# A change to a kernel

A Trainium2 kernel in Tile. Each change is traced through the code before it is run; then its result is given, and at the end why.

## The inputs

From the reference program:

~~~python
D_MODEL = 1024
BATCH = 1
SEQ = 1024
DEPTH = 1
DEC_BATCH = 1
DEC_SEQ = 256
PAST_LEN = 128
D_PLE = 256
D_CONV = D_MODEL // 2
D_RWKV = D_MODEL // 2
HEAD_SIZE = 64
N_HEADS = D_RWKV // HEAD_SIZE
LORA_W = 64
LORA_A = 64
LORA_G = 128
D_FF = 11 * D_MODEL // 4
NORM_EPS = 1e-6
GN_EPS = HEAD_SIZE * 1e-5
IN_SIZES = (D_CONV, D_CONV, D_CONV, D_RWKV, D_RWKV, D_RWKV,
            LORA_W + LORA_A, LORA_W + LORA_A, LORA_G, D_MODEL, D_MODEL)
IN_COLS = sum(IN_SIZES)
kernel_name = 'hybrid_bidir_conv_rwkv7_encoder'
_drawn_inputs = setup_inputs
def setup_inputs(seed: int = 0) -> dict:
    key = jax.random.key(seed)
    ks = iter(jax.random.split(key, 48))
    L = DEPTH
    def nrm(shape, scale):
        return scale * jax.random.normal(next(ks), shape, jnp.float32)
    def gain(shape):
        return 1.0 + nrm(shape, 0.05)
    return {
        'x_prompt': nrm((BATCH, SEQ, D_MODEL), 1.0),
        'x_sample': nrm((DEC_BATCH, DEC_SEQ, D_MODEL), 1.0),
        'p_prompt': nrm((DEPTH, BATCH, SEQ, D_PLE), 1.0),
        'p_sample': nrm((DEPTH, DEC_BATCH, DEC_SEQ, D_PLE), 1.0),
        'norm_mix_pre': gain((L, D_MODEL)),
        'norm_mix_post': gain((L, D_MODEL)),
        'norm_ffn_pre': gain((L, D_MODEL)),
        'norm_ffn_post': gain((L, D_MODEL)),
        'norm_ple_post': gain((L, D_MODEL)),
        'w_in': nrm((L, D_MODEL, IN_COLS), D_MODEL ** -0.5),
        'conv_w': nrm((L, 3, D_CONV), 3 ** -0.5),
        'conv_b': nrm((L, D_CONV), 0.02),
        'w_branch_a': nrm((L, D_CONV, D_MODEL), D_CONV ** -0.5),
        'shift_mu': jax.random.uniform(next(ks), (L, 2, LORA_W + LORA_A), jnp.float32, 0.2, 0.8),
        'decay_w0': -3.0 + nrm((L, 2, D_RWKV), 1.5),
        'decay_w2': nrm((L, 2, LORA_W, D_RWKV), 0.1),
        'iclr_a0': nrm((L, 2, D_RWKV), 0.5),
        'iclr_a2': nrm((L, 2, LORA_A, D_RWKV), LORA_A ** -0.5),
        'gate_g2': nrm((L, LORA_G, D_RWKV), LORA_G ** -0.5),
        'k_k': 0.85 + nrm((L, D_RWKV), 0.05),
        'k_a': 1.0 + nrm((L, D_RWKV), 0.05),
        'r_k': nrm((L, N_HEADS, HEAD_SIZE), 0.1),
        'gn_w': gain((L, D_RWKV)),
        'gn_b': nrm((L, D_RWKV), 0.02),
        'w_branch_b': nrm((L, D_RWKV, D_MODEL), D_RWKV ** -0.5),
        'w_out': nrm((L, D_MODEL, D_MODEL), D_MODEL ** -0.5),
        'w_up': nrm((L, D_MODEL, 2 * D_FF), D_MODEL ** -0.5),
        'ffn_conv_w': nrm((L, 3, 2 * D_FF), 3 ** -0.5),
        'ffn_conv_b': nrm((L, 2 * D_FF), 0.02),
        'w_down': nrm((L, D_FF, D_MODEL), D_FF ** -0.5),
        'w_ple': nrm((L, D_PLE, D_MODEL), D_PLE ** -0.5),
        'w_ple_gate': nrm((L, D_MODEL, D_MODEL), D_MODEL ** -0.5),
    }
def setup_inputs(seed=0):
    import zlib
    import numpy as np
    out = dict(_drawn_inputs(seed))
    spreads = {}
    factors = {'conv_b': 4.466,
     'decay_w2': 3.699,
     'k_k': 3.633,
     'k_a': 3.395,
     'gn_w': 3.322,
     'gn_b': 8.0,
     'ffn_conv_b': 3.845}
    for name, (base, spread) in spreads.items():
        noise = np.random.default_rng([zlib.crc32(name.encode()), seed]).standard_normal(out[name].shape)
        drawn = base * np.exp(spread * noise) if base else spread * noise
        out[name] = __import__('jax').numpy.asarray(drawn.astype(out[name].dtype))
    for name, factor in factors.items():
        out[name] = (out[name] * factor).astype(out[name].dtype)
    return out
~~~

## The kernel

This version passes the check below. Parts that the changes do not touch are left out, as marked.

~~~python
import numpy as np
import concourse.bass as bass
import concourse.tile as tile
from concourse import mybir
F32 = mybir.dt.float32
F32R = mybir.dt.float32r
AF = mybir.ActivationFunctionType
ALU = mybir.AluOpType
PSUM = bass.MemoryType.PSUM
DRAM = bass.MemoryType.DRAM
D = 1024
T = 1280
NT = 10
NCH = 20
DC = 512
# ... lines 16 to 20 left out
OFF = dict(hc=0, b=512, c=1024, r=1536, k=2048, v=2560, zf=3072, zb=3200, gd=3328,
# ... lines 22 to 51 left out
class B:
    def __init__(self, tc, I, O):
        self.tc, self.nc, self.I, self.O = tc, tc.nc, I, O
    def sb(self, pool, shape, dt=F32, tag=None, bufs=None):
        kw = {} if bufs is None else dict(bufs=bufs)
        return pool.tile(shape, dt, name=tag, tag=tag, **kw)
    def split(self, x, hi, lo, lo_eng=None, hi_eng=None):
        nc = self.nc
        (hi_eng or nc.scalar).copy(hi, x)
        (lo_eng or nc.vector).tensor_tensor(lo, x, hi.bitcast(F32), ALU.subtract)
    def weight(self, pool, src, tag, bufs, lo_eng=None, raws=2, dma=None):
        nc = self.nc
        K, M = src.shape
        kt = K // 128
        raw = self.sb(pool, [128, kt, M], F32, "raw", raws)
        lo = self.sb(pool, [128, kt, M], F32R, tag + "l", bufs)
        hi = self.sb(pool, [128, kt, M], F32R, tag + "h", bufs)
# ... lines 69 to 84 left out
    def newton(self, pool, ms, s, n, tag, V, R=None):
# ... lines 86 to 101 left out
def build(tc, I, O, dbg=None, upto=99):
    b = B(tc, I, O)
    nc = tc.nc
    sb = b.sb
    V, A, G, PE, SP = nc.vector, nc.scalar, nc.gpsimd, nc.tensor, nc.sync
# ... lines 107 to 110 left out
    def to_in(d, nm, hp, t, w=128):
# ... lines 112 to 151 left out
    bon = sb(cp, [128, NT, 8], F32, "bon")
# ... lines 153 to 161 left out
    PE, V, A, G, SP = (Pin(e) for e in free)
# ... lines 163 to 175 left out
        PE.matmul(out, sh, mh, start=k == 0, stop=False)
        PE.matmul(out, sh, ml, start=False, stop=False)
        PE.matmul(out, sl, mh, start=False, stop=k == last)
    sides = []
# ... lines 180 to 182 left out
    def run_side(n=1000, qs=(soon, sides)):
        for q in qs:
            while q and n > 0:
                q.pop(0)()
                n -= 1
    class Block:
# ... lines 189 to 195 left out
        def split(self, _):
            self.w = sb(wp, [128, 8, 128], F32R, "wh", 2), sb(wp, [128, 8, 128], F32R, "wl", 2)
            A.copy(self.w[0], self.raw)
            yield
            self.low.tensor_tensor(self.w[1], self.raw, self.w[0].bitcast(F32), ALU.subtract)
# ... lines 201 to 212 left out
    class Pair:
# ... lines 214 to 218 left out
        def split(self, p):
            return self.blocks[p].split(0)
# ... lines 221 to 232 left out
    class VBlock:
# ... lines 234 to 236 left out
        def load(self, kb):
            src = I["w_in"][0, :, OFF["v"]:OFF["v"] + DC].rearrange("(k p) (h q v) -> q k p h v", p=128, q=2, v=64)[self.par]
# ... lines 239 to 242 left out
        def split(self, kb):
            if kb == 0:
                hi, lo = sb(wp, [128, 4, 256], F32R, "wh", 2), sb(wp, [128, 4, 256], F32R, "wl", 2)
            elif self.par == 0:
                hi, lo = sb(wq, [128, 4, 256], F32R, "cvy"), sb(wq, [128, 4, 256], F32R, "cvp")
            else:
                hl = sb(wk, [128, 2, 4, 256], F32R, "ZL2")
                hi, lo = hl[:, 0], hl[:, 1]
            A.copy(hi, self.raw[kb])
            yield
            V.tensor_tensor(lo, self.raw[kb], hi.bitcast(F32), ALU.subtract)
            self.w.append((hi, lo))
# ... lines 255 to 435 left out
        raw, hi, lo = S1["lw", d], sb(p1b, [128, 2, DC], F32R, f"lw{d}h"), sb(p1b, [128, DC], F32R, f"lw{d}l")
# ... lines 437 to 439 left out
    def lora(d, hp, which):
# ... lines 441 to 448 left out
        if which == 0:
            L = sb(p1, [128, NCH, 65], F32, "o5", 4)
# ... lines 451 to 471 left out
    def conv(i):
        def begin_hc():
            cv["p"] = sb(wq, [128, 1284], F32, "cvp")
            for c in (0, 1025, 1026, 1283):
                G.memset(cv["p"][:, c:c + 1], 0.0)
# ... lines 477 to 486 left out
        def ev_b(ps, t0, n, po):
            run_side(3, (soon,))
# ... lines 489 to 499 left out
    for hp in range(4):
# ... lines 501 to 512 left out
    class Branch:
# ... lines 514 to 516 left out
        def load(self, _):
            self.raw = sb(wp, [128, 4, 128], F32, "raw", 2)
            SP.dma_start(self.raw, I[("w_branch_a", "w_branch_b")[self.which]][0, :, self.j * 128:(self.j + 1) * 128].rearrange("(k p) m -> p k m", p=128))
        def split(self, _):
            self.w = sb(wp, [128, 4, 128], F32R, "wh", 2), sb(wp, [128, 4, 128], F32R, "wl", 2)
            A.copy(self.w[0], self.raw)
            yield
            V.tensor_tensor(self.w[1], self.raw, self.w[0].bitcast(F32), ALU.subtract)
# ... lines 525 to 530 left out
        def units(self):
            (hi, lo), th, j = self.w, self.th, self.j
            for q, (t0, n) in enumerate(TTS):
                xh, xl = br[self.which][q]
                ps = sb(pmm, [128, 512], F32, "mm")[:, 0:n]
                for k in range(4):
                    mm3(ps, (hi[:, k, :], lo[:, k, :]), (xh[:, k, :], xl[:, k, :]), k, 3)
                    yield n / 512 * 0.65
# ... lines 539 to 547 left out
            else:
                run_side()
# ... lines 550 to 553 left out
    class Out:
# ... lines 555 to 557 left out
        def load(self, p):
            raw = sb(wp, [128, 2, 512], F32, "raw", 2)
            SP.dma_start(raw, I["w_out"][0, p * 256:p * 256 + 256, self.h * 512:self.h * 512 + 512].rearrange("(k p) m -> p k m", p=128))
            self.raw.append(raw)
        def split(self, p):
            if p % 2 == 0:
                tg = ("yc", "ob")[self.h] + str(p // 2)
                br["wo", self.h, p // 2] = sb(ab, [128, 4, 512], F32R, tg + "h"), sb(ab, [128, 4, 512], F32R, tg + "l")
            hi, lo = (t[:, 2 * (p % 2):2 * (p % 2) + 2, :] for t in br["wo", self.h, p // 2])
            A.copy(hi, self.raw[p])
            yield
            V.tensor_tensor(lo, self.raw[p], hi.bitcast(F32), ALU.subtract)
        def units(self):
            for i in self.tiles:
                for h in ((self.h,) if self.parts else (0, 1)):
                    yield from half_out(i, h)
                    t = turns[i][h] if i in turns else None
                    if t is not None:
                        yield from to_u2(t)
    HALF = 3
    turns = {4: (None, 0), 5: (1, None), 6: (2, 3), 8: (4, 5), 9: (6, 7)}
    def half_out(i, h):
# ... lines 580 to 583 left out
        for k in range(8):
            hi, lo = br["wo", h, k // 4]
            mm3(ps, (MG[q][:, k, 0, tk], MG[q][:, k, 1, tk]), (hi[:, k % 4, :], lo[:, k % 4, :]), k, 7)
            yield 0.65
# ... lines 588 to 594 left out
        A.activation(ps, ps, AF.Square, accum_out=br["ss", i][:, h:h + 1])
# ... lines 596 to 600 left out
    def x1(i):
        xs, S = xss[i], {}
# ... lines 603 to 605 left out
        def squares(nm, src):
            S[nm] = sb(wg, [128, 1], F32, nm + "ss", 2)
            A.activation(xs, src, AF.Square, accum_out=S[nm])
# ... lines 609 to 613 left out
        def scaled(nm, src, g):
            rs = b.newton(wg, *S[nm], 1, nm, V)
            V.scalar_tensor_tensor(xs, src, rs, g, ALU.mult, ALU.mult)
# ... lines 617 to 619 left out
        def load():
            if i + 2 < NT:
# ... lines 622 to 628 left out
    def to_u2(i):
        while ("x1", i) not in br:
            run_side(1)
        if i < 3:
            t = sb(wp, [128, 2, 4, 128], F32, "wl" if i < 2 else "wh", 2)
            U2[i] = t[:, 0], t[:, 1]
        elif i == 3:
            U2[i] = [sb(wg, [128, 4, 128], F32, nm) for nm in ("gnw", "gnb")]
        for j in range(2):
            ps = sb(pmm, [128, 4, 128], F32, "mm")
            for k in range(4):
                PE.transpose(ps[:, k, :], xss[i][:, (4 * j + k) * 128:(4 * j + k + 1) * 128], ident)
                yield 0.11
            if i < 4:
                t = U2[i][j]
            elif i < 8:
                t = sb(wq, [128, 4, 128], F32, "gth", 2)
            else:
                t = last[:, 4 * j:4 * j + 4, (i - 8) * 128:(i - 7) * 128]
            (A.copy if j else V.tensor_copy)(t, ps)
            if 3 < i < 8:
                SP.dma_start(d_u2[j * 512:(j + 1) * 512, (i - 4) * 128:(i - 3) * 128].rearrange("(k p) t -> p k t", p=128), t)
        if i == 0:
            Bt["a"] = sb(ga, [128, 4, 2, 4, 4, 64], F32R, "MG0")
        if i < 4:
            fs = sums(lambda q, h: Bt[AT[q][0]][:, AT[q][1], h, :, i:i + 1], i, 1, *(halves_of(t) for t in U2[i]))
            side(fs[0:7])
            build.extend(fs[7:])
    halves_of = lambda t: t.rearrange("p k (n h t) -> p k n h t", h=2, t=64)
    build, Bt = [], {}
    AT = {0: ("a", 0), 1: ("a", 1), 5: ("a", 2), 3: ("a", 3), 4: ("b", 0), 2: ("b", 1), 6: ("b", 2)}
    def sums(dst, i, n, t1, t2):
# ... lines 661 to 665 left out
        def split(q, x):
            def f():
                A.copy(dst(q, 0), x)
                flush()
                prev.append(lambda: V.tensor_tensor(dst(q, 1), x, dst(q, 0).bitcast(F32), ALU.subtract))
            return f
# ... lines 672 to 679 left out
        return [split(0, b11), split(1, b21), split(5, b22), split(3, b12), flush, mix, store,
                split(4, b12), split(2, b22), split(6, b21), flush]
# ... lines 682 to 689 left out
    for i in range(HALF, NT):
        items.append(Out(1, (i,), 0))
# ... lines 692 to 698 left out
    PC, at = {}, 0
    X0 = {}
    def load_x0(i):
        if i < NT:
            X0[i] = sb(wq, [128, D], F32, "cvy") if i == 4 else sb(p0, [128, D], F32, "x", 5)
            SP.dma_start(X0[i], tok("x", i))
    def stats(i):
        if i < NT:
# ... lines 707 to 709 left out
            G.tensor_scalar(ms, ss, 1.0 / D, 1e-6, ALU.mult, ALU.add)
    def root(i):
        if i < NT:
            s = S1["s", i] = sb(p0, [128, 1], F32, "s", 3)
            A.activation(s, S1["ms", i], AF.Sqrt)
            S1["rs", i] = b.newton(p0, S1["ms", i], s, 1, f"n0{i % 3}", V if i == 0 else G, V)
    def scale(i):
        if i < NT:
# ... lines 718 to 720 left out
    SP.dma_start(cst[:, 0:128], I["consts"][:, 0:128])
    SP.dma_start(gmix, I["norm_mix_pre"].broadcast_to((128, D)))
# ... lines 723 to 728 left out
    G.memset(warm, 1.0)
# ... lines 730 to 741 left out
    for i in range(NT):
# ... lines 743 to 745 left out
        if i == 2:
            SP.dma_start(cst[:, 128:], I["consts"][:, 128:C_EARLY])
            for name, n in (("conv_w", 12), ("conv_b", 4), ("shift_mu", 2), ("decay_w0", 8),
                            ("iclr_a0", 8), ("k_k", 4), ("k_a", 4), ("r_k", 4)):
                ap = I[name]
                flat = ap.rearrange({2: "a b -> (a b)", 3: "a b c -> (a b c)"}[len(ap.shape)])
                SP.dma_start(prow[at:at + n, :], flat.rearrange("(r p) -> r p", p=128))
                PC[name] = at
                at += n
            pc = lambda name, i: pcol[:, PC[name] + i:PC[name] + i + 1]
        scale(i + 1)
        pss = []
        for j in range(2):
            ps = sb(pt, [128, 4, 128], F32, "tp")
            for k in range(4):
                PE.transpose(ps[:, k, :], S1["xs", i][:, (4 * j + k) * 128:(4 * j + k + 1) * 128], ident)
            uh = U[:, 4 * j:4 * j + 4, 0, i * 128:(i + 1) * 128]
            A.copy(uh, ps)
            pss.append((ps, uh))
        for j, (ps, uh) in enumerate(pss):
# ... lines 766 to 768 left out
        if i in (2, 3):
            for _ in fill.split_next():
                pass
        if i == 6:
            ps = sb(pt, [128, 4, 128], F32, "tp")
            PE.transpose(ps[:, 0, 0:at], prow[0:at, :], ident[0:at, 0:at])
            V.tensor_copy(pcol[:, 0:at], ps[:, 0, 0:at])
# ... lines 776 to 778 left out
        if i == 6:
            raw = sb(p0, [128, DC], F32, "sm", 1)
            for par in range(2):
                SP.dma_start(raw[:, par * 256:(par + 1) * 256].rearrange("p (h v) -> p h v", v=64),
                             I["gate_g2"][0].rearrange("k (h p v) -> p k h v", p=2, v=64)[par])
# ... lines 784 to 792 left out
    SP.dma_start(cs1, I["consts"][:, C_SCAN:C_BO])
    SP.dma_start(blocks, I["consts"][:, C_BO:C_WI])
# ... lines 795 to 797 left out
    def mix(n, jobs, lead=0.0, used=0.0):
        go(lead)
        run_side()
# ... lines 801 to 813 left out
    js = [lambda i=i: g_out(i) for i in range(NT)]
# ... lines 815 to 817 left out
    for hp in range(4):
# ... lines 819 to 829 left out
    for i in (0, 4, 8):
        bonus_t(i, min(4, NT - i))
        go(0.4)
    run_side()
    close(p1b, p1, psm, pt)
    pg = pool("pg", 4, PSUM)
    pa = pool("pa", 1, PSUM)
    wg = pool("wg", 1, side="right")
    wk = pool("wk", 1, side="right")
    LS = [sb(wk, [128, 3, 8, 64], F32, f"LS{i}") for i in range(3)]
    ZL = {}
    MT = [sb(wk, [128, 8, 64], F32, f"MT{i}") for i in range(2)]
# ... lines 842 to 846 left out
    halves = [slice(0, 64), slice(64, 128)]
    def load_x(n):
# ... lines 849 to 852 left out
        for src, x in ((d_in[d], slice(0, 386)), (d_kr, slice(386, 642))):
            SP.dma_start(st[n]["X"][:, :, x], src[:, g, :].rearrange("(h p) x -> p h x", p=128))
    def load_v(n):
# ... lines 856 to 858 left out
        SV = st[n]["SV"] = sb(wk, [128, 2, 2, 4, 64], F32, "SV", 2)
        if n in (0, 8, 10, 18):
            for par in range(2):
                V.memset(SV[halves[par], chunks(n)[0], par], 0.0)
        for par in range(2):
            SP.dma_start(SV[halves[1 - par], :, par].rearrange("t c h v -> t c (h v)"), vv(d_v, g, par))
    def a_prep(n):
# ... lines 866 to 868 left out
        S = st[n]
        ld = {nm: S["X"][:, :, lo:hi].rearrange("p h (c t) -> p h c t", c=2) for nm, (lo, hi) in IN.items()}
        inc, prv = (slice(1, 65), slice(0, 64)) if d == 0 else (slice(0, 64), slice(1, 65))
        P = S["P"] = sb(wk, [128, 8, 65], F32, "P", 3)
        Pi = sb(wk, [128, 8, 64], F32, "Pi", 1)
        K = S["K"] = sb(wk, [128, 8, 128], F32, "K", 1)
        L = LS[n % 3]
# ... lines 876 to 879 left out
        fs = [lambda: A.activation(u4(Pi), ld["L"][:, :, :, inc], AF.Exp, scale=EXPC / 2),
              lambda: A.activation(u4(P), ld["L"], AF.Exp, scale=-EXPC / 2)]
        for par in range(2):
            rw, co, qo = halves[par], par * 64, (1 - par) * 64
            fs += [lambda rw=rw, co=co: V.tensor_tensor(u4(K[rw, :, co:co + 64]), ld["nb"][rw], u4(Pi[rw]), ALU.mult),
                   lambda rw=rw, qo=qo: V.tensor_tensor(u4(K[rw, :, qo:qo + 64]), ld["kd"][rw], u4(Pi[rw]), ALU.mult),
                   lambda rw=rw, par=par: V.tensor_tensor(u4(L[rw, par]), ld["kk"][rw], u4(P[rw, :, prv]), ALU.mult)]
        fs.append(lambda: V.tensor_tensor(u4(L[:, 2]), ld["r"], u4(P[:, :, inc]), ALU.mult))
        fs.append(lambda: load_x(n + 1))
        return fs
    def a_gram(n, h):
        d, g = steps[n]
        S = st[n]
        K, L, Zl, AT = S["K"], LS[n % 3], ZL[n % 3], S["AT"]
        bc = lambda c: cst[:, c:c + 64].unsqueeze(1).broadcast_to((128, 4, 64))
        MS, MQ = bc(C_MS[d]), bc(C_MQ[d])
        pss = [sb(pg, [128, 4, 128], F32, "g") for par in range(2)]
        us = slice(4 * h, 4 * h + 4)
        for u in range(4):
            for par in range(2):
                rw = halves[par]
                PE.matmul(pss[par][:, u, :], K[rw, 4 * h + u, :], L[rw, par::2 - par, 4 * h + u, :], start=True, stop=True)
        cc, qc = slice(0, 64), slice(64, 128)
        for par in range(2):
            rw, ow, co, qo, ps = halves[par], halves[1 - par], par * 64, (1 - par) * 64, pss[par]
            V.tensor_tensor(AT[rw, us], ps[rw, :, cc], MS[rw], ALU.mult)
            V.tensor_tensor(L[ow, par, us], ps[ow, :, cc], MS[ow], ALU.mult)
# ... lines 907 to 911 left out
    def a_t(n):
        K, Zl = st[n]["K"], ZL[n % 3]
        pss = [sb(pg, [128, 8, 64], F32, "g") for par in range(2)]
        for u in range(8):
            for par in range(2):
                PE.transpose(pss[par][:, u, :], K[halves[par], u, :], ident[halves[par], halves[par]])
        for par in range(2):
            A.copy(Zl[:, par, :, par * 64:par * 64 + 64], pss[par])
    def load_u(n):
# ... lines 921 to 924 left out
        SP.dma_start(st[n]["W"], I["consts"][:, C_WI:C_N].rearrange("p (c j) -> p c j", c=8))
    def b_inv(n):
        d, g = steps[n]
        S = st[n]
        Ut = S["U"]
        W = S["W"]
        for i in (range(31) if d == 0 else range(31, 0, -1)):
# ... lines 932 to 935 left out
            G.tensor_tensor(tm[:, cs, js], W[:, cs, i:i + 1].broadcast_to((128, nc_, nj)),
                            Ut[:, i:i + 1, js].broadcast_to((128, nc_, nj)), ALU.mult)
            G.tensor_tensor(W[:, cs, js], W[:, cs, js], tm[:, cs, js], ALU.add)
# ... lines 939 to 949 left out
    def b_back(n):
        d, g = steps[n]
        Mt, dW = MT[n % 2], st[n]["dW"]
        c1, c2, r1, r2 = quads(d)
        if n in (0, 1, 10, 11):
            for par in range(2):
                V.memset(Mt[r2[par], :, c1], 0.0)
        for par in range(2):
            for h in range(2):
                q = par * 2 + h
                SP.dma_start(Mt[q * 32:q * 32 + 32, :, h * 32:h * 32 + 32], dW[q * 8:q * 8 + 8].rearrange("u s j -> s u j"))
    def b_d(n):
# ... lines 962 to 964 left out
        for par in range(2):
            V.transpose(Dm[r1[par]], MT[n % 2][r1[par], :, c1])
    def b_x2(n):
        d, g = steps[n]
        S = st[n]
# ... lines 970 to 972 left out
        for u in range(8):
            for par in range(2):
                PE.matmul(ps[r2[par], u, :], S["AT"][r1[par], u, c2], S["D"][r1[par], u, :], start=True, stop=True)
        for par in range(2):
            A.copy(X2[r2[par]], ps[r2[par]])
    def b_m21(n):
        d, g = steps[n]
        S, Mt = st[n], MT[n % 2]
        c1, c2, r1, r2 = quads(d)
        ps = sb(pg, [128, 4, 128], F32, "g")[:, 0:2, :].rearrange("p a (b j) -> p (a b) j", j=32)
        for u in range(8):
            for par in range(2):
                PE.matmul(ps[r1[par], u, :], S["X2"][r2[par], u, :], Mt[r2[par], u, c2], start=True, stop=True)
        for par in range(2):
            A.copy(Mt[r1[par], :, c2], ps[r1[par]])
    def chunks(n):
        return (0, 1) if steps[n][0] == 0 else (1, 0)
    def c_p1(n, ci):
        S, c = st[n], chunks(n)[ci]
        SV, L = S["SV"], LS[n % 3]
        ps1 = sb(pa, [128, 4, 64], F32, "p1")
        for hp in range(4):
            for par in range(2):
                rw = halves[par]
# ... lines 997 to 1007 stand in the diff
        for par in range(2):
# ... lines 1009 to 1017 stand in the diff
        for par in range(2):
            A.copy(SV[halves[par], c, par], ps2[halves[par]])
    def c_z(n, ci):
        d, g = steps[n]
        S, order = st[n], chunks(n)
        c = order[ci]
        P, SV, Zl, Sc, psy = u4(S["P"]), S["SV"], ZL[n % 3], S["Sc"], S["psy"]
        pcx = 64 if d == 0 else 0
        if not (ci == 1 and n in (7, 9, 17, 19)):
            ps3 = sb(pa, [128, 4, 64], F32, "p1")
            nSV, nc_ = (SV, order[1]) if ci == 0 else (st[n + 1]["SV"], chunks(n + 1)[0])
            for hp in range(4):
                for par in range(2):
                    rw, co = halves[par], par * 64
                    PE.matmul(ps3[rw, hp, :], Zl[:, par, 2 * hp + c, co:co + 64], SV[:, c, par, hp, :], start=True, stop=True)
            V.tensor_tensor(Sc, ps3, Sc, ALU.add)
            for par in range(2):
                rw = halves[par]
                V.tensor_tensor(nSV[rw, nc_, par], Sc[rw], P[rw, :, c, pcx:pcx + 1].broadcast_to((64, 4, 64)), ALU.mult)
        for hp in range(4):
            for par in range(2):
                ow, qo = halves[1 - par], (1 - par) * 64
                PE.matmul(psy[ow, hp, :], Zl[:, par, 2 * hp + c, qo:qo + 64], SV[:, c, par, hp, :], start=False, stop=hp == 3, skip_group_check=True)
        if ci == 0:
            S["Y"] = sb(wk, [128, 2, 4, 64], F32, "Y", 1)
        A.copy(S["Y"][:, c], psy)
        if ci == 1:
            for par in range(2):
                SP.dma_start(vv(d_y[d], g, par), S["Y"][halves[1 - par]].rearrange("t c h v -> t c (h v)"))
    gnw, gnb = sb(wg, [128, DC], F32, "gnw"), sb(wg, [128, DC], F32, "gnb")
    for t, nm in ((gnw, "gn_w"), (gnb, "gn_b")):
        for par in range(2):
            SP.dma_start(t[:, par * 256:(par + 1) * 256].rearrange("p (h v) -> p h v", v=64),
                         I[nm][0].rearrange("(h p v) -> p h v", p=2, v=64)[par].unsqueeze(0).broadcast_to((128, 4, 64)))
    def gn_load(g):
# ... lines 1053 to 1055 left out
        for t, src in zip(t4, (d_y[0], d_y[1], d_v, d_g)):
            SP.dma_start(t.rearrange("t (q m) -> t q m", q=2), src[:, tk, :].rearrange("q t m -> t q m"))
        return t4
    def group_norm(g, t4):
        tk = slice(g * 128, (g + 1) * 128)
        y, y2, v, q = t4
        h8 = lambda t: t.rearrange("p (h v) -> p h v", v=64)
        bc = lambda t: t.unsqueeze(2).broadcast_to((128, 8, 64))
        V.tensor_tensor(y, y, y2, ALU.add)
        yield
        mean = sb(wg, [128, 8], F32, "gm", 2)
        V.tensor_reduce(mean, h8(y), mybir.AxisListType.X, ALU.add)
# ... lines 1068 to 1082 stand in the diff
        V.tensor_tensor(h8(y), h8(y), bc(rs), ALU.mult)
        yield
        V.tensor_tensor(y, y, gnw, ALU.mult)
        yield
        V.tensor_tensor(y, y, gnb, ALU.add)
        yield
        V.tensor_tensor(y, y, v, ALU.add)
        yield
# ... lines 1091 to 1096 left out
    run_side()
# ... lines 1098 to 1107 left out
    run_side()
# ... lines 1109 to 1126 left out
    gn = iter(())
    def gap(us, g=0):
        k = max(1, round(us / 0.8))
        for _ in range(k):
            fill.run(us * share / k)
            if g:
                next(gn, None)
    for n in range(N):
        share = max(0.0, fill.left - TAIL) / (N - n) / 18.6
        nx, nx2 = n + 1 < N, n + 2 < N
        run_side()
# ... lines 1138 to 1176 left out
        for _ in gn:
# ... lines 1178 to 1181 left out
    close(wk, pa, pg)
# ... lines 1183 to 1185 left out
    br[0] = [pair(f"yc{q}", n) for q, (t0, n) in enumerate(TTS)]
    br[1] = [pair(f"ob{q}", n) for q, (t0, n) in enumerate(TTS)]
    def stage_yc(i):
        yc = sb(ab, [128, T], F32, "aj", 3)
        SP.dma_start(yc, d_yc[i * 128:(i + 1) * 128, :])
        fs = []
        for q, (t0, n) in enumerate(TTS):
            fs += [lambda q=q, t0=t0, n=n: A.copy(br[0][q][0][:, i, :], yc[:, t0:t0 + n]),
# ... lines 1194 to 1200 stand in the diff
    side(ycs[0] + [lambda: ycs.append(stage_yc(3))] + ycs[1] + [lambda: load_ob(0, 2)] + ycs[2] + [lambda: load_ob(2, 2)])
    side([lambda i=i: ycs[3][i]() for i in range(6)] + rest(group_norm(gl_g, gl_t)) + [lambda: load_ob(4, 4)])
    obs = {}
    def load_ob(i, n):
        while n > 0:
# ... lines 1206 to 1210 left out
            for j, t in enumerate(ts):
# ... lines 1212 to 1214 left out
    def stage_ob(i):
# ... lines 1216 to 1218 left out
        for k in range(4):
            PE.transpose(ps[:, k, :], obs[i][:, k * 128:(k + 1) * 128], ident)
        hi, lo = (t[:, :, tk] for t in br[1][q])
# ... lines 1222 to 1224 left out
    run_side()
# ... lines 1226 to 1236 left out
    for i in range(NT):
# ... lines 1238 to 1248 left out
    SP.dma_start(gpost, I["norm_mix_post"].broadcast_to((128, D)))
    SP.dma_start(gffn, I["norm_ffn_pre"].broadcast_to((128, D)))
# ... lines 1251 to 1256 left out
    NK = FF // 128
    NG = NK // 2
    visits = [(kb, (j,)) for j in range(2) for kb in range(N0)] + [(kb, (0, 1)) for kb in range(N0, NK - 2)]
    visits += [(kb, (j,)) for j in range(2) for kb in (NK - 2, NK - 1)]
    ks_ = [kb for kb, js in visits if 1 in js]
    NV, NP = len(visits), 2 * N0
    TILES = (slice(0, 4), slice(4, 10))
    raws, S3, combs, blocks, unread = {}, {}, {}, {}, {}
    def raw_pool(v):
        return (gr, "raw2") if v > 1 and v % 2 == 0 else (wp, "raw")
    def load_up(v):
        if v < NV:
# ... lines 1269 to 1277 stand in the diff
        v += NP
        if v >= NV:
            between()
            return
        (a11, a12), (a21, a22) = ((r[:, 0:4], r[:, 4:8]) for r in raws[v])
        if q == 0:
            S3[v] = sb(u5, [128, 4, 128], F32, "S3", 2)
            V.tensor_tensor(S3[v], a11, a21, ALU.subtract)
            V.tensor_tensor(a21, a21, a22, ALU.add)
        x = (a11, a12, a11, a21, S3[v], a12, a22)[q]
# ... lines 1288 to 1290 left out
        V.tensor_tensor(c[:, 1], x, c[:, 0].bitcast(F32), ALU.subtract)
        if q == 0:
            V.tensor_tensor(a11, a21, a11, ALU.subtract)
        elif q == 1:
            V.tensor_tensor(a12, a12, a11, ALU.subtract)
        elif q == 6:
# ... lines 1297 to 1303 stand in the diff
        t, x = AT[q] if j == 0 else (1, q)
        return Bt[t][:, x, s, k].rearrange("p n t -> p (n t)")
    def conv_in(v):
        if v < N0:
            return [early[:, v % 2 * 1024 + 512 * i:v % 2 * 1024 + 512 * i + 512] for i in range(2)]
        return [Ct[:, (2 * v + i) % 3, :] for i in range(2)]
    def writes(v, i):
        if v >= N0:
            assert unread.get((2 * v + i) % 3) is None
            unread[(2 * v + i) % 3] = v
            if visits[v][1] == (1,):
                SP.dma_start(conv_in(v)[i][:, 0:512], d_c[2 * (visits[v][0] % (NK - 2 - N0)) + i])
    def ends(v):
        kb, js = visits[v]
# ... lines 1318 to 1325 left out
    def plain(v, run):
        kb, (j,) = visits[v]
# ... lines 1328 to 1330 left out
        for i in range(2):
# ... lines 1332 to 1336 left out
            elif v + 1 < NP:
# ... lines 1338 to 1341 left out
            for h in range(2):
                ps = sb(pm5, [128, 512], F32, *(("X", 4), ("Y", 2))[h])[:, 0:n]
                for kh in range(2):
                    q = ((0, 3), (1, 5))[kh][h]
                    for k in range(4):
                        w = (hi, lo)
                        for s, t in ((0, 0), (0, 1), (1, 0)):
                            PE.matmul(ps, w[s][:, 4 * kh + k], right(j, q, t, k), start=kh == k == s == t == 0, stop=kh == 1 and k == 3 and s == 1)
                    run()
                    yield i, h, kh
                A.copy(tiles_of(cin, i, h, ts), ps.rearrange("p (n t) -> p n t", t=64))
        if v + 1 == NP:
            left(2)
        ends(v)
    def visit(v, between):
        kb, js = visits[v]
        cin = conv_in(v)
        X, Y, keep = {}, {}, {}
        for q in range(7):
            g = 7 * (v - NP) + q
            c = combs.pop(g)
            left(g + 3, between)
            if q in (1, 4):
                writes(v, q // 4)
            for j in js:
                ts = TILES[j]
                n = (ts.stop - ts.start) * 64
                if q == 0:
                    X[j] = sb(pm5, [128, 512], F32, "X", 4)[:, 0:n]
                elif q in (1, 3):
                    Y[j] = sb(pm5, [128, 512], F32, "Y", 2)[:, 0:n]
                ps = (X, Y)[q in (1, 3, 5)][j]
                for k in range(4):
                    for s, t in ((0, 0), (0, 1), (1, 0)):
                        PE.matmul(ps, c[:, s, k], right(j, q, t, k), start=q in (0, 1, 3) and k == s == t == 0, stop=k == 3 and s == 1, skip_group_check=True)
                pv = ps.rearrange("p (n t) -> p n t", t=64)
                if q in (0, 2, 3):
                    t = keep[q, j] = sb(u5, [128, 384], F32, "t", 5)[:, 0:n]
                    A.copy(t, ps)
                elif q == 6:
                    A.copy(tiles_of(cin, 1, 0, ts), pv)
                else:
                    i, h, t = {1: (0, 0, 0), 4: (1, 1, 3), 5: (0, 1, 2)}[q]
                    V.tensor_tensor(tiles_of(cin, i, h, ts), pv, keep[t, j].rearrange("p (n t) -> p n t", t=64), ALU.add)
            yield q
        ends(v)
    def convolved(v):
        kb, cin, hh = visits[v][0], conv_in(v), []
        cbs = kb, kb + NK
        def first(i):
            if i == 0:
                hh.append(sb(u5, [128, 2, T], F32, "h", 2))
# ... lines 1394 to 1406 left out
    fw = I["ffn_conv_w"][0].rearrange("a (r p) -> (a r) p", p=128)
    SP.dma_start(fr[:, 0, :], fw[0:128])
    SP.dma_start(fr[0:4, 1, :], fw[128:132])
    SP.dma_start(fr[4:48, 1, :], I["ffn_conv_b"][0].rearrange("(r p) -> r p", p=128))
    fill.until(len(items) - 3)
    ps = sb(pmm, [128, 512], F32, "mm")
    PE.transpose(ps[:, 0:128], fr[:, 0, :], ident)
    PE.transpose(ps[:, 128:176], fr[0:48, 1, :], ident[0:48, 0:48])
# ... lines 1415 to 1423 left out
    while fill.at < len(items) or fill.cur is not None:
# ... lines 1425 to 1430 left out
    run_side()
    dump("x1", d_x1)
    close(pm4)
    early = sb(gp, [128, 4096], F32, "MGb")
    last = early[:, 2048:4096].rearrange("p (k t) -> p k t", k=8)
    pm5 = pool("pm5", 1, PSUM, waits="tile")
    close(ab, wg, wq)
# ... lines 1438 to 1443 stand in the diff
        SP.dma_start(t, d_u2[:, (i - 4) * 128:(i - 2) * 128].rearrange("(k p) t -> p k t", p=128))
        pieces.append((i, t))
    pieces.append((8, last))
    Bt[1] = sb(u5, [128, 7, 2, 4, 6, 64], F32R, "B1")
    fs = [sums(lambda q, h, i=i: Bt[1][:, q, h, :, i - 4:i - 2], i, 2, *(halves_of(t[:, 4 * j:4 * j + 4]) for j in range(2))) for i, t in pieces]
    side(fs[0][0:5] + fs[1][0:5])
# ... lines 1450 to 1459 stand in the diff
        run_side(1)
    Ct = sb(gp, [128, 3, T], F32, "MGb")
    for v in range(N0, NP):
        if v == NP - 1:
            t1 = sb(u5, [128, 4, NT, 64], F32, "h", 2)
            SP.dma_start(t1, d_t1.rearrange("(k p) (n t) -> p k n t", p=128, t=64))
        for at in plain(v, two):
            pass
    acts, wds, araw, wraw = {}, {}, {}, {}
# ... lines 1469 to 1472 left out
    def load_down(n, to=None):
        if n < NK:
            wraw[n] = to if to is not None else sb(gr, [128, D], F32, "raw2", 2)
            SP.dma_start(wraw[n], I["w_down"][0, ks_[n] * 128:(ks_[n] + 1) * 128, :])
    def act_tile(n):
        return AC[:, n % 4] if n % 4 < 2 else WA[:, 2560 * (n % 4 - 2):2560 * (n % 4 - 1)].rearrange("p (s t) -> p s t", s=2)
    def split_act(n):
        if n < NK:
            a = acts[n] = act_tile(n)
            b.split(araw[n], a[:, 0, :], a[:, 1, :], V, A)
    def split_down(n):
        if n < NK:
            if n % 4 == 0:
                hi, lo = WA[:, 5120:6144], WA[:, 6144:7168]
            elif n % 4 == 1:
# ... lines 1488 to 1505 stand in the diff
            AC, WD = sb(gb, [128, 2, 2, T], F32R, "act"), sb(gb, [128, D], F32R, "wd")
            t = sb(ga, [128, 2, T], F32, "MG0")
            for n in range(2):
                load_act(n, t[:, n, :])
        elif v == NV - 2:
            sides[0:0] = [lambda: split_act(0), lambda: split_act(1)]
            for n in range(2):
                load_down(n, sb(raw_pool(NV - 2)[0], [128, D], F32, raw_pool(NV - 2)[1], 2))
    run_side()
    close(u5, pm5)
# ... lines 1516 to 1519 left out
    f = sb(p5, [128, NT, D], F32, "f")
# ... lines 1521 to 1527 left out
    def down(g, i):
        tk, pss = slice(i * 128, (i + 1) * 128), []
        for h in range(2):
            hs = slice(h * 512, (h + 1) * 512)
            ps = sb(pm5 if g + 1 < NG else pmm, [128, 512], F32, "mm")
            a, w = [acts[2 * g + k] for k in range(2)], [wds[2 * g + k] for k in range(2)]
            prod(ps, 2, lambda k: (a[k][:, 0, tk], a[k][:, 1, tk]), lambda k: (w[k][0][:, hs], w[k][1][:, hs]))
            pss.append(ps)
            if g + 1 < NG:
                add_down(g, i, h, ps)
        return pss
# ... lines 1539 to 1545 left out
    def load_wg():
        j = len(graws)
        if j < 10:
            raw = sb(wp, [128, D], F32, "raw", 2) if j % 4 < 2 else sb(p5, [128, D], F32, "h", 2)
            if j < 8:
                raw, h, k = raw.rearrange("p (k m) -> p k m", k=2), j // 4, j % 4 * 256
                SP.dma_start(raw, I["w_ple_gate"][0, k:k + 256, h * 512:(h + 1) * 512].rearrange("(k p) m -> p k m", p=128))
            else:
                SP.dma_start(raw, I["w_ple"][0, (j - 8) * 128:(j - 7) * 128, :])
            graws.append(raw)
    def split_wg(j):
        if j < 10:
            k = 2 * (j % 4)
            hi, lo = (WG[j // 4][:, k:k + 2, i, :] if j < 8 else wpe[:, i, j - 8, :] for i in range(2))
            b.split(graws[j], hi, lo, G, A)
            load_wg()
    for g in range(NG - 1):
        if g == NG - 2:
            for j in range(4):
# ... lines 1565 to 1572 stand in the diff
                load_down(n + 2)
            if g == NG - 2:
                if i == 6:
                    wpe = sb(gp, [128, 2, 2, D], F32R, "MGb")
                split_wg(i)
    A.activation(sb(p5, [128, 1], F32, "n3s", 2), ident[:, 0:1], AF.Sqrt)
    gf, gl = sb(wp, [128, D], F32, "wh", 2), sb(wp, [128, D], F32, "wh", 2)
    SP.dma_start(gf, I["norm_ffn_post"].broadcast_to((128, D)))
    SP.dma_start(gl, I["norm_ple_post"].broadcast_to((128, D)))
# ... lines 1582 to 1585 left out
    def p6_load(i):
        if i < NT:
            m = M[i] = {}
            m["p"] = sb(wp, [128, 256], F32, "raw", 2)
            SP.dma_start(m["p"], I["p_prompt"][0, 0, toks(i), :] if i < 8 else I["p_sample"][0, 0, toks(i - 8), :])
# ... lines 1591 to 1604 left out
    def transposed(src, nk, dst):
        for j in range(0, nk, 4):
            n = min(4, nk - j)
            ps = sb(pm, [128, 4, 128], F32, "tp", 2)[:, 0:n]
            for k in range(n):
                PE.transpose(ps[:, k, :], src[:, (j + k) * 128:(j + k + 1) * 128], ident)
# ... lines 1611 to 1615 left out
    def turn_p(i):
        if i < NT:
            pT = M[i]["pT"] = pTs[:, i % 2]
            transposed(M[i]["p"], 2, pT)
    def gated(i):
        xT = M[i]["xT"]
        t = M[i]["t"] = sb(wp, [128, D], F32, "wl", 2)
        for h in range(2):
# ... lines 1624 to 1626 left out
            if h == 0:
                turn_p(i + 1)
    def embedded(i):
        pT, t = M[i]["pT"], M[i]["t"]
        for h in range(2):
# ... lines 1632 to 1635 left out
            if i == NT - 1:
                squares(i, f"n4{h}", t[:, hs])
    def finish_last():
        i = NT - 1
# ... lines 1640 to 1644 left out
        for h, e in ((0, G), (1, V)):
# ... lines 1646 to 1653 left out
        SP.dma_start(O["y_prompt"][0, toks(i), :] if i < 8 else O["y_sample"][0, toks(i - 8), :], t)
    def last_adds(i, pss):
        for h, ps in enumerate(pss):
            add_down(NG - 1, i, h, ps)
    close(pm5)
# ... lines 1659 to 1676 stand in the diff
        if i == NT:
            finish_last()
            break
        if i > 0:
            squares(i - 1, "n4", M[i - 1]["t"])
            root(i - 1, "n4", 4e-6)
        if i + 1 < NT:
# ... lines 1684 to 1690 stand in the diff
            turn(i + 1)
        else:
            A.activation(sb(p5, [128, 1], F32, "n3s", 2), ident[:, 0:1], AF.Sqrt)
        embedded(i)
    close(p5, wp, gb, gr, ga, gp, pm, pmm, cp, dr)
SCRATCH = 1024
_INS = ['x_prompt', 'x_sample', 'p_prompt', 'p_sample', 'norm_mix_pre', 'norm_mix_post',
        'norm_ffn_pre', 'norm_ffn_post', 'norm_ple_post', 'w_in', 'conv_w', 'conv_b',
        'w_branch_a', 'shift_mu', 'decay_w0', 'decay_w2', 'iclr_a0', 'iclr_a2', 'gate_g2',
        'k_k', 'k_a', 'r_k', 'gn_w', 'gn_b', 'w_branch_b', 'w_out', 'w_up', 'ffn_conv_w',
        'ffn_conv_b', 'w_down', 'w_ple', 'w_ple_gate']
_OUTS = [('y_prompt', (1, 1024, 1024)), ('y_sample', (1, 256, 1024))]
def kernel(**inputs):
# ... lines 1704 to 1706 left out
    arrays, I, O = {}, {}, {}
    for name in _INS:
        a = np.ascontiguousarray(inputs[name])
        arrays[f"in_{name}"] = a
        I[name] = nc.dram_tensor(f"in_{name}", a.shape, mybir.dt.from_np(a.dtype), kind="ExternalInput").ap()
    c = constants()
    arrays["in_consts"] = c
    I["consts"] = nc.dram_tensor("in_consts", c.shape, F32, kind="ExternalInput").ap()
    for name, shape in _OUTS:
        O[name] = nc.dram_tensor(f"out_{name}", shape, F32, kind="ExternalOutput").ap()
    with tile.TileContext(nc) as tc:
        build(tc, I, O)
    r = run_bass_kernel_spmd(nc, [arrays], core_ids=[0])
    return tuple(r.results[0][f"out_{name}"] for name, _ in _OUTS)
~~~

## The check

Each version is built for the chip and then run in the instruction-level simulator with its race detector on. The run must end, and the outputs must be finite and agree with the reference within bounds. A version can fail by a data race, a semaphore race, a deadlock, NaN or inf, wrong values, a read of memory that it has not written, or a refusal by the build. The simulator fills memory that was never written with NaN and refuses most reads of bytes that still belong to an earlier tile. Tile gives a tile its slot at its first write; tiles of one tag take their slots in the order in which the code first writes them, while other ready work may be reordered; a deadlock over slots is found when the kernel is built.

## Change 1, to the kernel above

~~~diff
--- before.py
+++ after.py
@@ -997,11 +997,6 @@
                 PE.matmul(ps1[rw, hp, :], L[:, par, 2 * hp + c, :], SV[:, c, par, hp, :], start=True, stop=True)
         R = S["R"] = sb(wk, [128, 4, 64], F32, "R", 1)
         A.copy(R, ps1)
-        psy = S["psy"] = sb(pa, [128, 4, 64], F32, "y")
-        for hp in range(4):
-            for par in range(2):
-                rw, ow = halves[par], halves[1 - par]
-                PE.matmul(psy[ow, hp, :], L[rw, 2, 2 * hp + c, :], SV[rw, c, par, hp, :], start=hp == 0, stop=False, skip_group_check=True)
     def c_keep(n, ci):
         S, c = st[n], chunks(n)[ci]
         Sc = S["Sc"] = sb(wk, [128, 4, 64], F32, "Sc", 1)
@@ -1009,9 +1004,13 @@
             A.copy(Sc[halves[par]], S["SV"][halves[par], c, par])
     def c_sa(n, ci):
         S, c = st[n], chunks(n)[ci]
-        SV, Mt = S["SV"], MT[n % 2]
+        SV, Mt, L = S["SV"], MT[n % 2], LS[n % 3]
         ps2 = sb(pa, [128, 4, 64], F32, "p1")
+        psy = S["psy"] = sb(pa, [128, 4, 64], F32, "y")
         for hp in range(4):
+            for par in range(2):
+                rw, ow = halves[par], halves[1 - par]
+                PE.matmul(psy[ow, hp, :], L[rw, 2, 2 * hp + c, :], SV[rw, c, par, hp, :], start=hp == 0, stop=False, skip_group_check=True)
             for par in range(2):
                 rw = halves[par]
                 PE.matmul(ps2[rw, hp, :], Mt[rw, 2 * hp + c, :], S["R"][rw, hp, :], start=True, stop=True)
@@ -1068,15 +1067,17 @@
         V.tensor_scalar(mean, mean, 1.0 / 64, None, ALU.mult)
         yield
         V.tensor_tensor(h8(y), h8(y), bc(mean), ALU.subtract)
+        yield
         A.activation(y2, y, AF.Square)
         yield
         yield
         var = sb(wg, [128, 8], F32, "gv", 2)
         V.tensor_reduce(var, h8(y2), mybir.AxisListType.X, ALU.add)
         V.tensor_scalar(var, var, 1.0 / 64, 64e-5, ALU.mult, ALU.add)
+        V.tensor_tensor(h8(v), h8(v), bc(bon[:, g, :]), ALU.mult)
+        yield
         s = sb(wg, [128, 8], F32, "grs")
         A.activation(s, var, AF.Sqrt)
-        V.tensor_tensor(h8(v), h8(v), bc(bon[:, g, :]), ALU.mult)
         yield
         rs = b.newton(wg, var, s, 8, "gr", V)
         yield
@@ -1194,7 +1195,7 @@
                    lambda q=q, t0=t0, n=n: V.tensor_tensor(br[0][q][1][:, i, :], yc[:, t0:t0 + n], br[0][q][0][:, i, :].bitcast(F32), ALU.subtract)]
         return fs
     def rest(gen):
-        return [lambda: next(gen, None) for _ in range(12)]
+        return [lambda: next(gen, None) for _ in range(14)]
     ycs = [stage_yc(i) for i in range(3)]
     go(4.0)
     fill.pace = 0.3
@@ -1269,9 +1270,13 @@
             raws[v] = []
             for vb in range(2):
                 c = (visits[v][0] + vb * NK) * 128
+                src = I["w_up"][0, :, c:c + 128].rearrange("(k p) m -> p k m", p=128)
+                if v == 2 and vb == 0:
+                    raws[v].append(S2)
+                    continue
                 pl, tg = raw_pool(v)
                 r = sb(pl, [128, 8, 128], F32, tg, 2)
-                SP.dma_start(r, I["w_up"][0, :, c:c + 128].rearrange("(k p) m -> p k m", p=128))
+                SP.dma_start(r, src)
                 raws[v].append(r)
     def left(g, between=lambda: None):
         v, q = divmod(g, 7)
@@ -1297,7 +1302,11 @@
             load_up(v + 2)
     def block(v, i):
         hi, lo = blocks[v, i] = sb(wp, [128, 8, 128], F32R, "wh", 2), sb(wp, [128, 8, 128], F32R, "wl", 2)
-        b.split(raws[v][i], hi, lo, V, A)
+        if isinstance(raws[v][i], list):
+            for h, r in enumerate(raws[v][i]):
+                b.split(r, hi[:, 4 * h:4 * h + 4], lo[:, 4 * h:4 * h + 4], V, A)
+        else:
+            b.split(raws[v][i], hi, lo, V, A)
         if i == 1:
             load_up(v + 2 if v else 1)
     def right(j, q, s, k):
@@ -1438,6 +1447,10 @@
     u5 = pool("u5", 1, side="right", waits="tile")
     for shape, tg, n in (([128, 384], "t", 5), ([128, 4, 128], "S3", 2)):
         sb(u5, shape, F32, tg, n)
+    S2 = [sb(u5, [128, 4, 128], F32, "S3", 2) for _ in range(2)]
+    for h, r in enumerate(S2):
+        c = visits[2][0] * 128
+        SP.dma_start(r, I["w_up"][0, h * 512:h * 512 + 512, c:c + 128].rearrange("(k p) m -> p k m", p=128))
     pieces = []
     for i in (4, 6):
         t = sb(u5, [128, 8, 256], F32, "h", 2)
@@ -1450,10 +1463,10 @@
     one, two = lambda: run_side(1), lambda: run_side(2)
     for v in range(N0):
         for at in plain(v, one):
-            if v == 0 and at in ((0, 1, 1), (1, 1, 0)):
-                for _ in to_u2(8 + at[0]):
+            if (v, at) in ((0, (0, 1, 1)), (1, (0, 0, 1))):
+                for _ in to_u2(8 + v):
                     pass
-                if at[0]:
+                if v:
                     load_up(2)
                     side(fs[2] + fs[0][5:] + fs[1][5:])
     while len(sides) > 12:
@@ -1488,18 +1501,21 @@
                 hi, lo = WA[:, 7168:8192], WD
             else:
                 lo, hi = sb(wp, [128, D], F32R, "wl", 2), sb(wp, [128, D], F32R, "wh", 2)
-            b.split(wraw[n], hi, lo, V if n < 2 else G, A)
+            b.split(wraw[n], hi, lo, V if n < 4 else G, A)
             wds[n] = hi, lo
+    spread = iter((1, 1, 2, 1, 1, 2, 2))
     for v in range(NP, NV):
-        for q in visit(v, two):
+        for q in visit(v, (lambda: run_side(next(spread))) if v == NV - 4 else two):
             if v == NP and q == 0:
                 b.split(t1[:, :, 0:4], Bt["a"][:, 3, 0], Bt["a"][:, 3, 1], V, A)
+            if v == NP and q == 1:
                 b.split(t1[:, :, 4:10], Bt[1][:, 3, 0], Bt[1][:, 3, 1], V, A)
             if v == NV - 1 and q in (3, 4):
                 if q == 3:
                     WA = sb(ga, [128, 8192], F32R, "MG0")
                 split_down(q - 3)
-        run_side(len(sides) - 12)
+        if v != NV - 4:
+            run_side(len(sides) - 12)
         if v == NV - 3:
             close(gb)
             gb = pool("gd", 1, side="left", waits="tile")
@@ -1565,8 +1581,8 @@
                 load_wg()
         for i in range(NT):
             down(g, i)
-            if i in (2, 5):
-                n = 2 * g + 2 + (i == 5)
+            if i in ((2, 5) if g else (5, 8)):
+                n = 2 * g + 2 + (i > (2, 5)[g == 0])
                 split_act(n)
                 split_down(n)
                 load_act(n + 3)
@@ -1659,18 +1675,19 @@
     pm = pool("pm6", 1, PSUM, waits="tile")
     p6_load(0)
     p6_load(1)
-    for i in range(4):
+    LEAD = 5
+    for i in range(LEAD):
         last_adds(i, down(NG - 1, i))
         if i == 0:
             squares(0, "n3", f[:, 0, :])
             root(0, "n3", 1e-6)
-        if i == 1:
-            turn_p(0)
         if i == 2:
             to_x2(0)
+        if i == 3:
+            turn_p(0)
     turn(0)
     for i in range(NT + 1):
-        pss = down(NG - 1, i + 4) if i + 4 < NT else []
+        pss = down(NG - 1, i + LEAD) if i + LEAD < NT else []
         if i + 1 < NT:
             squares(i + 1, "n3", f[:, i + 1, :])
             root(i + 1, "n3", 1e-6)
@@ -1684,7 +1701,7 @@
             to_x2(i + 1)
         if i > 0:
             finish(i - 1)
-        last_adds(i + 4, pss)
+        last_adds(i + LEAD, pss)
         p6_load(i + 2)
         gated(i)
         if i + 1 < NT:
~~~

### Trace

1. Hunks in order.
 - `c_p1`/`c_sa`: the first `psy` products (tag "y", pool `pa`) move into `c_sa`, interleaved with `ps2` (tag "p1").
 - `group_norm`: two more yields, and the `v` product moves ahead of the root. `rest` makes 14 calls.
 - `load_up`, `block`: visit 2's first raw becomes `S2`, two [128,4,128] tiles of tag "S3" in `u5`.
 - After the `u5` pool opens: two DMAs fill `S2`.
 - Plain loop: `to_u2(9)`, `load_up(2)` and `side(...)` move from visit 0 to visit 1.
 - `split_down`: V for n < 4. `spread` holds seven counts for visit NV-4, and the drain after that visit is skipped. The second `t1` split moves to q == 1.
 - `down` loop, g == 0: splits at i = 5 and 8.
 - Last phase: `LEAD` = 5, and `turn_p(0)` moves to i == 3.

2. Do the moved `psy` matmuls still see the old state? They read `SV[rw, c, par]`. The overwrite is `A.copy(SV[halves[par], c, par], ps2[halves[par]])`, at the end of the same `c_sa`, after all eight products. `c_keep` only reads that state. The read precedes the write in code order, so the copy is ordered behind it. `L` is now named in `c_sa` as `LS[n % 3]`, the tile `c_p1` used; its next owner is step n+3.

3. Does the interleave break an accumulation? At hp = 0, par 0 starts on partitions 64-127 and par 1 on 0-63. `start` clears the bank on the written quadrants only, as the Trainium skill's PSUM page says, so neither start clears the other. hp = 1..3 find clear bits on their own columns and overwrite. `ps2` uses start=True everywhere, but it holds the other tag's tile, and two live tiles do not share a bank. `c_z` then adds to `psy` with start=False and finds the bits set. The two row tiles writing `psy` hit different quadrants. Values hold.

4. Can tags "y" and "p1" deadlock? `ps2` needs `ps1` freed by `A.copy(R, ps1)`, which was issued in `c_p1`. `psy` needs the previous `A.copy(S["Y"][:, c], psy)`, issued in an earlier `c_z`. Except for ci == 1 at n in (7, 9, 17, 19), where it skips the state, that `c_z` also makes the state `c_p1` reads, so it is earlier in code. No cycle forms. The main-loop calls themselves are left out.

5. `group_norm` yields. The printed old body has ten yields up to `y + v`, the new one twelve. `rest` grows by the same two, 12 to 14, so the hidden tail runs as far as before. The other user drains with `for _ in gn`. `V.tensor_tensor(h8(v), ...)` still precedes the add of `v`.

6. `S2` contents. `src` for visit 2, vb 0 has columns c = visits[2][0]*128. `S2[h]` holds rows h*512 + k*128 + p, which the old layout put at k index 4h + k. `block` writes `hi[:, 4*h:4*h+4]` from it, so h = 0 fills 0-3 and h = 1 fills 4-7. That matches. Could the list reach `left`, which slices `r[:, 0:4]`? Only visits from NP = 2*N0 up arrive there. The new trigger needs visit 1 inside range(N0), so N0 is at least 2 and NP at least 4. Visit 2 is then plain.

7. Is `raws[2]` present before `block(2, 0)`? The trigger fires at visit 1, yield (0, 0, 1), the second yield. The `elif v + 1 < NP` arm looks like the i == 1 case, with the i == 0 arm calling `block(v, 1)`; its body is left out. On that reading `block(2, 0)` follows the trigger. `load_up(3)` may now come before `load_up(2)`, but they use "raw" and "raw2", so their slots are independent.

8. Slots of "S3". Both are filled by DMA, last read in `block(2, 0)`, and next written by `S3[NP]`, which comes after. The tag already had two buffers of this shape, so no space is added. For "raw2", visit 2 takes one tile; `load_up(4)` follows `block(2, 1)`'s reads, so both its tiles find slots.

9. Late `side(...)`. It adds 11 + 6 + 6 = 23 items. `while len(sides) > 12` leaves at most the last 12, which are `fs[0][5:]` and `fs[1][5:]`. All of `fs[2]`, the reader of `last`, is therefore issued before `Ct` takes "MGb" and before plain visits with j = 1 read indices 0, 1, 3 and 5 of `Bt[1]`. `to_u2(9)` writes columns 2048 and up, while visit 1's outputs are 1024-2047. They are disjoint.

10. The `t1` split at q == 1. In visit NP, index 3 of `Bt[1]` is first read at q = 3; q = 1 and 2 read indices 1 and 2. The split sits after the yield of q = 1, so the write is in time. Does `t1` living longer starve "h"? The next "h" tile belongs to visit NP-1's convolution, whose items run only after visit NP-2's have run, and those free the other slot. With allocation from a free pool there is no cycle.

11. `spread`. `visit` calls `left` seven times, for q = 0..6. If the hidden lines of `left` call `between` once, seven values are used exactly; a second call would raise StopIteration. The call's place is left out. Running sums are 1, 2, 4, 5, 6, 8, 10. Does a conv input get overwritten early? Slots are (2v+i) % 3, so visit NV-4's second output, at q == 4, reuses NV-5's first. Six items have run by then, against ten before. With 12 left over from NV-5, six would be the first half if the two halves are even. `assert unread.get(...) is None` would stop the build otherwise. The item list is left out, so this is the least settled place. At NV-3, q == 1 needs NV-5's second input finished: 10 + 2 + 2 = 14 items by then, above 12.

12. Splits at g == 0. i = 5 gives n = 2 and i = 8 gives 2 + (8 > 5) = 3; both are ready before `down(1, 0)`. For g > 0, i = 2 and 5 give 2g+2 and 2g+3 as before. Subtraction on V with SBUF operands is legal.

13. `LEAD` = 5. The prologue covers tiles 0-4, and loop i = 0..4 covers 5-9. From i = 5, `pss` is [] and `last_adds` does nothing. `squares(i+1)` reads a row finished by then. `turn_p(0)` at i = 3 still precedes `gated(0)` and `embedded(0)`, and `p6_load(2)` comes after it, so "raw" has a freed slot.

14. Weighing. No printed line shows a fault. The remaining risk is the build stopping at the `unread` assertion or at an exhausted `spread`, both of which turn on left-out lines; the counts 6 at q == 4 and 7 calls fit it. The riskiest new access is the late `psy` read of `SV`, closed by its place before `A.copy(SV[halves[par], c, par], ...)`. The forecast is that the version passes.

Verdict before the run: it passes the check (chance of passing: 84 in 100).

### Result

The version passed the check. It also gave the right result on a Trainium2 chip.

## Why change 1 passed

A near version produced NaN or inf:

~~~text
NonfiniteError: d_ob_64 has 65536 nan elements, 100%
~~~

From that version to this one:

~~~diff
--- before.py
+++ after.py
@@ -1196,5 +1196,5 @@
         return fs
     def rest(gen):
-        return [lambda: next(gen, None) for _ in range(12)]
+        return [lambda: next(gen, None) for _ in range(14)]
     ycs = [stage_yc(i) for i in range(3)]
     go(4.0)
~~~

The easiest place to break was the generator budget in `rest`. Each call of `next(gen, None)` advances `group_norm` to its next `yield`. The printed body had ten yields up to `V.tensor_tensor(y, y, v, ALU.add)` and now has twelve, so work after the twelfth needs a thirteenth call. The old twelve calls left two for the tail; `for _ in range(14)` leaves the same two.

The near version differs in that number alone. With 12 calls it stops at the yield after the `v` add, so the left-out tail of the last group, likely its gate and its store, is never issued. The message fits: 65536 elements is 128 × 512, one whole token group, and all of it is NaN, the simulator's fill for memory never written. The name `d_ob_64` points to the branch output; that it is the tensor `load_ob` reads is likely. The rule is in the code: a fixed count of calls must cover every segment of the generator. The main-loop path drains with `for _ in gn`, so it does not depend on a count.

The trace in hindsight. The forecast was right. Step 5 decided it: ten yields became twelve and the calls grew from 12 to 14, which the near run confirms. Step 14 ranked other risks higher and did not name this one. The recounts agree: 11 + 6 + 6 = 23 items, `spread` sums 1, 2, 4, 5, 6, 8, 10, and 14 items by visit NV-3. Steps 7, 10 and 11 rested on left-out lines or a guess: the arm that calls `block`, the order of the convolution items, and the place of `between`. The pass settles that the build meets neither the `unread` assertion nor an exhausted `spread`. It also settles the doubt over `raws[2]` and the slots of "h".

To carry over. When a change adds a `yield` to a generator that some caller advances a fixed number of times, recount the segments through the final store against that number, for each caller separately.
